# Transformer layer with dilated attention, chunked retention, gated mixing and MLP

A Trainium2 kernel in raw Bass for eight cores, and a series of changes to it. Each change is traced through the code, then its result is given.

The program records every instruction through `op` and `dma` with the tiles that it reads and writes; a scheduler with a priority heap then orders the recorded work, and semaphores carry the dependences between engines. Attention runs over three groups with windows of 128, 512 and 2048 and four heads each, and the third group combines the three partial results. Retention then runs over sixteen chunks of 128 rows through `ret_in`, `ret_mix` and `ret_norm`, with `ret_sample` handling four extra rows after chunk 1. SBUF tiles sit at hand-computed offsets, rings rotate through a few buffers of each kind, and eight PSUM banks are dealt out by small rings. Each DMA names its completion semaphore by a key, which for ring buffers is the buffer's own name.

## The inputs

The reference program's inputs, by name, type and shape, before any split over the cores:

~~~text
x_prompt: float32 [8, 2048, 1024]
x_sample: float32 [32, 1, 1024]
state_ret: float32 [1, 32, 8, 64, 128]
cache_k_w128: float32 [1, 32, 128, 4, 128]
cache_v_w128: float32 [1, 32, 128, 4, 128]
cache_k_w512: float32 [1, 32, 512, 4, 128]
cache_v_w512: float32 [1, 32, 512, 4, 128]
cache_k_w2048: float32 [1, 32, 2048, 4, 128]
cache_v_w2048: float32 [1, 32, 2048, 4, 128]
p_prompt: float32 [1, 8, 2048, 256]
p_sample: float32 [1, 32, 1, 256]
ln1_g: float32 [1, 1024]
w_in: float32 [1, 1024, 9728]
ret_gn_g: float32 [1, 1024]
w_ret_br: float32 [1, 1024, 1024]
w_att_br: float32 [1, 512, 1024]
w_out: float32 [1, 1024, 1024]
ln2_g: float32 [1, 1024]
w_up: float32 [1, 1024, 4096]
w_down: float32 [1, 4096, 1024]
w_ple: float32 [1, 256, 1024]
w_ple_gate: float32 [1, 1024, 1024]
rel_bias: float32 [32, 12]
lnf_g: float32 [1024]
~~~

## The kernel

This version passes the check below. Parts that the changes do not touch are left out, as marked.

~~~python
import math
import numpy as np
import ml_dtypes
import concourse.bass as bass
import concourse.mybir as mybir
from concourse.bass_utils import run_bass_kernel_spmd
F32 = mybir.dt.float32
BF16 = mybir.dt.bfloat16
AF = mybir.ActivationFunctionType
ALU = mybir.AluOpType
AX = mybir.AxisListType
S = 2048
NT = 2052
D = 1024
EPS = 1e-6
WINS = (128, 512, 2048)
DILS = (1, 4, 16)
NEG = -30000.0
def esize(ap):
    n = 1
    for d in ap.shape[1:]:
        n *= d
    return n
class Probe:
    def __init__(self, eng):
        self.eng = eng
        self.us = 0.0
    def matmul(self, out, lhsT=None, rhs=None, **kw):
        n = max(esize(out) / 2400.0 + 0.002, 0.077 if lhsT.shape[0] > 64 else 0.052)
        if lhsT.dtype == F32:
            n = max(4 * n, 0.3)
        self.us += n
# ... lines 33 to 50 left out
    def activation(self, out=None, in_=None, func=None, bias=0.0, scale=1.0, accum_out=None):
        self._elem(out, in_, (bias, scale))
        if accum_out is not None:
            self.us += 0.19
    def copy(self, out=None, in_=None):
        self._elem(out, in_)
    def tensor_copy(self, out=None, in_=None):
        self._elem(out, in_)
    def tensor_tensor(self, out=None, in0=None, in1=None, op=None):
        self._elem(out, in0)
        if op == ALU.pow:
            self.us += 0.15 + 0.155 * esize(out)
    def tensor_scalar(self, out=None, in0=None, scalar1=None, scalar2=None, op0=None, op1=None):
        self._elem(out, in0, (scalar1, scalar2))
    def scalar_tensor_tensor(self, out=None, in0=None, scalar=None, in1=None, op0=None, op1=None):
        self._elem(out, in0, (scalar,))
    def tensor_reduce(self, out=None, in_=None, axis=None, op=None, negate=False):
        self._elem(out, in_)
    def reciprocal(self, out=None, in_=None):
        self._elem(out, in_)
    def bn_stats(self, out=None, in_=None):
        self._elem(out, in_)
    def memset(self, ap, value):
        self._elem(ap, None)
# ... lines 75 to 133 left out
    def tile(self, name, off, nbytes):
        return self.tiles([name], off, nbytes)[0]
# ... lines 136 to 177 left out
    def op(self, fn, reads=(), writes=(), after=()):
        o = self.P.record(self, fn, reads, writes, after=after)
        p = Probe(self.name)
        fn(p)
        o.us = p.us
        return o
    def dma(self, out, in_, semkey, reads=(), writes=(), after=()):
        n = 1
        for d in out.shape:
            n *= d
        cast = out.dtype != in_.dtype
        nb = n * (2 if out.dtype == BF16 else 4)
        run = min(out.shape[-1] * (2 if out.dtype == BF16 else 4), in_.shape[-1] * (2 if in_.dtype == BF16 else 4), 32768)
        o = self.P.record(self, lambda e: e.dma_start(out=out, in_=in_), reads, writes, semkey=semkey,
                          nbytes=nb * 2 if cast else nb, after=after)
        o.us = 0.9 if self.name == "pool" else 0.12
        o.dmaus = o.nbytes * (40.0 / run + 0.05) / 16000.0
        return o
class Heap:
    def __init__(self):
        self.a = []
# ... lines 199 to 206 left out
    def pop(self):
        a = self.a
        top = a[0]
        last = a.pop()
        if a:
            a[0] = last
            i = 0
            n = len(a)
            while True:
                j = 2 * i + 1
                if j >= n:
                    break
                if j + 1 < n and a[j + 1] < a[j]:
                    j += 1
                if a[j] < a[i]:
                    a[i], a[j] = a[j], a[i]
                    i = j
                else:
                    break
        return top
DMA_LATENCY = 2.2
SEM_LATENCY = 0.12
PE_LATENCY = 0.2
# ... lines 230 to 245 left out
    def put(o):
        ready.setdefault(o.eng.name, Heap()).push((o.prio, o.i))
# ... lines 248 to 289 left out
def emit(P, order, engines, final):
# ... lines 291 to 293 left out
    def sem(key):
        if key not in sems:
            sems[key] = P.nc.semaphore(key).__enter__()
# ... lines 297 to 334 left out
CF = {}
# ... lines 336 to 339 left out
NCF = _o
NBLK = [(0, 411), (411, 411), (822, 411), (1233, 411), (1644, 408)]
UNIT_W = 512
class Ring:
    def __init__(self, items):
        self.items = items
        self.n = 0
    def next(self):
        it = self.items[self.n % len(self.items)]
        self.n += 1
        return it
def tiles_of(lo, hi):
    return range(lo // 128, (hi - 1) // 128 + 1)
# ... lines 353 to 365 left out
def build_program():
    nc = bass.Bass("TRN2", target_bir_lowering=False)
    P = Prog(nc)
    def din(name, shape, dt=F32):
        return nc.dram_tensor(name, list(shape), dt, kind="ExternalInput").ap()
    def dout(name, shape, dt=F32):
        return nc.dram_tensor(name, list(shape), dt, kind="ExternalOutput").ap()
    def dscr(name, shape, dt=F32):
        return nc.dram_tensor(name, list(shape), dt, kind="Internal").ap()
# ... lines 375 to 418 left out
    def view(name, off, nel, dt, parts=128):
        return P.mem(name, off, [parts, nel], dt)[:, :]
    def ringbuf(name, off, nel, dt, n, parts=128):
        nb = (nel * (4 if dt == F32 else 2) + 63) // 64 * 64
        out = []
        for i in range(n):
            nm = "%s%d" % (name, i)
            out.append((view(nm, off + i * nb, nel, dt, parts), P.tile(nm, off + i * nb, nb), nm))
        return Ring(out), off + n * nb
    ps = nc.psum_tensor("psum", [128, 8, 512], F32).__enter__()
    bank_t = [Tile("bank%d" % i, psum=True) for i in range(8)]
    def bank(i):
        return ps[:, i, :]
    def bankbf(i):
        return ps[:, i, :].bitcast(BF16)
    def dtile(name):
        return Tile(name)
    o = 0
    cf = view("cf_sb", o, NCF, F32)
    cf_t = P.tile("cf", o, NCF * 4)
    o += (NCF * 4 + 63) // 64 * 64
    identb = view("identb", o, 128, BF16)
    cb_t = P.tile("cb", o, 256)
# ... lines 442 to 446 left out
    gcol_t = P.tile("gcol", o, 32)
    o += 64
    g8 = view("g8", o, 128, F32, 8)
    g8_t = P.tile("g8", o, 512)
    o += 512
    C_END = (o + 63) // 64 * 64
    def smt(name, c0, n):
        return sm[:, c0:c0 + n], P.tile(name, o_sm + 4 * c0, 4 * n)
    def cfa(name, rows=128):
        a, w = CF[name]
        return cf[0:rows, a:a + w]
    identf = cfa("identf")
    nhalf = cfa("nhalf")
    OH = C_END
    OA = OH + 16 * NT
    OQ = OA + 8 * NT
    OW = OQ + 16 * NT
    OV1 = OW + 5 * 8192
    OV0 = OV1 + 16384
    OZ = OV0 + 16384
    END = P.size // 64 * 64
# ... lines 468 to 476 left out
    for g in (2, 1, 0):
        W = WINS[g]
# ... lines 479 to 489 left out
    def d2d(n=1):
        for _ in range(n):
            if d2d_left:
                a, b = d2d_left.pop(0)
                act.dma(a, b, "d2d", after=[P.ops[-1]])
    w_slots = []
    for i in range(5):
        w_slots.append((view("wi%d" % i, OW + 8192 * i, 4096, BF16), P.tile("wi%d" % i, OW + 8192 * i, 8192), "wi%d" % i))
    wring = Ring(w_slots)
    def load_in(col0):
        v, t, key = wring.next()
# ... lines 501 to 503 left out
    def load_group(g, which):
        return load_in({"q": 3072, "k": 4608, "v": 6144}[which] + 512 * g)
    OX = OQ + 16384
    gt1 = view("ln1b", OX, 1024, F32)
    gt1_t = P.tile("ln1b", OX, 4096)
    xring, o = ringbuf("xt", OX + 4096, 1024, F32, 3)
    hring, o = ringbuf("hb", OZ + 24576, 1024, BF16, 2)
    jring, o = ringbuf("jk", o, 1024, BF16, 2)
    sp.dma(gt1, ln1g[0:1, :].broadcast_to([128, D]), "c_gt", writes=[gt1_t])
    st0 = Ring([smt("st0_%d" % i, 4 * i, 4) for i in range(4)])
    def norm1(t):
        rows = 128 if t < 16 else 4
# ... lines 516 to 531 left out
        def tr(e):
# ... lines 533 to 535 left out
            return i
        pe.op(tr, reads=[hb_t, cb_t], writes=[bank_t[bi]])
        act.op(lambda e: e.copy(out=hT[:, :, t * 128:t * 128 + rows],
                                in_=bankbf(bi).rearrange("p (k c) -> p k c", k=8)[:, :, 0:rows]),
               reads=[bank_t[bi]], writes=[hT_t[t]])
    gring = Ring([0, 1, 2])
    def gemm(out, bi, pairs, reads):
        def fn(e):
# ... lines 544 to 546 left out
            return ins
        return pe.op(fn, reads=reads, writes=[bank_t[bi]])
    OT = OV1
    rbx = view("rbx", OT, 12, F32, 64)
    rbx_t = P.tile("rbx", OT, 48)
    ohg = view("ohg", OT + 64, 3 * 383, F32, 33)
    ohs = view("ohs", OT + 64 + 4608, 384, F32, 33)
    oh_t = P.tile("oh", OT + 64, 4608 + 1536)
    tv = view("tv", OT + 64 + 6144, 3 * 383, F32, 4)
    tv_t = P.tile("tv", OT + 64 + 6144, 4608)
# ... lines 557 to 559 left out
    def bias_tables():
# ... lines 561 to 563 left out
        sp.dma(ohs, ohs_d[:, :], "c_oh", writes=[oh_t])
        for g in range(3):
            b0 = gring.next()
            pe.op(lambda e, g=g, b0=b0: e.matmul(ps[0:4, b0, 0:383], lhsT=rbx[0:33, 4 * g:4 * g + 4],
                                                 rhs=ohg[:, 383 * g:383 * (g + 1)], start=True, stop=True),
                  reads=[rbx_t, oh_t], writes=[bank_t[b0]])
            act.op(lambda e, g=g, b0=b0: e.copy(out=tv[:, 383 * g:383 * (g + 1)], in_=ps[0:4, b0, 0:383]),
                   reads=[bank_t[b0]], writes=[tv_t])
            b1 = gring.next()
            pe.op(lambda e, g=g, b1=b1: e.matmul(ps[:, b1, 0:4], lhsT=ohs[:, 128 * g:128 * (g + 1)],
                                                 rhs=rbx[0:33, 4 * g:4 * g + 4], start=True, stop=True),
                  reads=[rbx_t, oh_t], writes=[bank_t[b1]])
            act.op(lambda e, g=g, b1=b1: e.copy(out=bs[:, 4 * g:4 * g + 4], in_=ps[:, b1, 0:4]),
                   reads=[bank_t[b1]], writes=[bs_t])
        for g in range(3):
            sp.dma(tvec[4 * g:4 * g + 4, :], tv[:, 383 * g:383 * (g + 1)], "c_tv", reads=[tv_t], writes=[tvec_t])
        for gh in range(12):
            sp.dma(tskew[gh, :].rearrange("(c n) -> c n", n=383), tvec[gh:gh + 1, :].broadcast_to([128, 383]),
                   "c_ts%d" % gh, reads=[tvec_t], writes=[tskew_t[gh]])
    o = OZ
    bring, o = ringbuf("bias", o, 256, F32, 2)
    sring, o = ringbuf("sc", o, 512, F32, 3)
    pring, o = ringbuf("pr", o, 512, BF16, 3)
    tring, o = ringbuf("pT", o, 512, BF16, 3)
    assert o <= OZ + 24576
    ZMID = OZ + 24576
    state = {}
    def late_rings():
        o = ZMID
        its = []
        for i in range(2):
            its.append((view("og%d" % i, o, 1560, F32), P.tile("ogl%d" % i, o, 4160), P.tile("ogs%d" % i, o + 4160, 2080), i))
            o += 6240
        state["og"] = Ring(its)
        state["kv"], o = ringbuf("kvst", o, 512, F32, 2)
        state["acc"], o = ringbuf("acc", o, 512, F32, 1)
        state["atk"], o = ringbuf("atk", o, 512, BF16, 1)
        state["kb"], o = ringbuf("kb", o, 512, BF16, 1)
        state["smq"], o = ringbuf("smq", o, 512, F32, 1)
        state["smk"], o = ringbuf("smk", o, 512, F32, 2)
        assert o <= END, (o, END)
    sslot = Ring([3, 4])
    pslot = Ring([5])
    oslot = Ring([6, 7])
    vbuf = [view("v0_", OV0, 8192, BF16).rearrange("p (t c) -> p t c", t=16),
            view("v1_", OV1, 8192, BF16).rearrange("p (t c) -> p t c", t=16)]
# ... lines 610 to 612 left out
    for i in range(2):
        qk_t.append([P.tile("qk%d_%d" % (i, j), OQ + 8192 * i + 1024 * j, 1024) for j in range(8)])
# ... lines 615 to 620 left out
    def open_v(g):
        b = g % 2
        off = (OV0, OV1)[b]
        v_t[b] = [P.tile("v%d_%d" % (b, t), off + 1024 * t, 1024) for t in range(16)]
# ... lines 625 to 630 left out
    def tm_tile(g, which, t, wv, w_t):
# ... lines 632 to 648 left out
        if which == "k" and g == 2:
            pi = pslot.next()
            def tr(e):
                for h in range(4):
                    i = e.transpose(out=bankbf(pi)[:, 128 * h:128 * (h + 1)], in_=kb[:, 128 * h:128 * (h + 1)], identity=identb)
                return i
            pe.op(tr, reads=[kb_t, cb_t], writes=[bank_t[pi]])
            act.op(lambda e: e.copy(out=kT4[:, :, 128 * t:128 * (t + 1)],
                                    in_=bankbf(pi)[:, 0:512].rearrange("p (h n) -> p h n", h=4)),
# ... lines 658 to 680 left out
    def unit(g, h, ts, Bt, B_t, og, og_t, ob):
# ... lines 682 to 684 left out
        vb = vbuf[g % 2]
        vt = v_t[g % 2]
        qT = qk[s_][:, 0:2048]
        segs = []
        co = 0
        for t in ts:
            nk = 128 if t % nb == 0 else 256
            segs.append((t, co, nk))
            co += nk
        ncol = co
        if g == 0:
            bl = sorted({t // 4 for t in ts} | {max(t - 1, 0) // 4 for t in ts})
            rd = [qk_t[s_][i] for i in bl] + [qk_t[s_][4 + i] for i in bl]
        else:
            rd = list(qk_t[s_])
        if g == 2:
            rd = list(qk_t[s_][:4]) + [state["kT4_t"][t] for t in ts]
        kT = kT4[:, h, :] if g == 2 else qk[s_][:, 2048:4096]
        sb_ = sslot.next()
        def mm_s(e):
            for (t, c, nk) in segs:
                k0 = 128 * (t + 1) - nk
                i = e.matmul(ps[:, sb_, c:c + nk], lhsT=qT[:, 128 * t:128 * (t + 1)], rhs=kT[:, k0:k0 + nk],
                             start=True, stop=True)
            return i
        pe.op(mm_s, reads=rd, writes=[bank_t[sb_]])
        sc, sc_t, _ = sring.next()
        pr, pr_t, _ = pring.next()
        i0 = ts[0] % 4
        if all(s[2] == segs[0][2] for s in segs):
            runs = [(0, len(segs), segs[0][2], 0)]
        else:
            runs = [(i, 1, s[2], s[1]) for i, s in enumerate(segs)]
        for (i, n, nk, c) in runs:
            sv = sc[:, c:c + n * nk].rearrange("p (i k) -> p i k", i=n)
            bv = Bt[:, 256 - nk:256].unsqueeze(1).broadcast_to([128, n, nk])
            dve.op(lambda e, c=c, n=n, nk=nk, sv=sv, bv=bv: e.scalar_tensor_tensor(
                out=sv, in0=ps[:, sb_, c:c + n * nk].rearrange("p (i k) -> p i k", i=n), scalar=scale, in1=bv,
                op0=ALU.mult, op1=ALU.add), reads=[bank_t[sb_], B_t], writes=[sc_t])
            dve.op(lambda e, i=i, n=n, sv=sv: e.tensor_reduce(out=og[:, i0 + i:i0 + i + n, 128], in_=sv, axis=AX.X, op=ALU.max,
                                                              negate=True), reads=[sc_t], writes=[og_t])
        for i, (t, c, nk) in enumerate(segs):
            act.op(lambda e, i=i, c=c, nk=nk: e.activation(out=pr[:, c:c + nk], in_=sc[:, c:c + nk], func=AF.Exp,
                                                           bias=og[:, i0 + i, 128:129], accum_out=og[:, i0 + i, 129:130]),
                   reads=[sc_t, og_t], writes=[pr_t, og_t])
        pi = pslot.next()
        def tr(e):
            for c in range(0, ncol, 128):
                i = e.transpose(out=bankbf(pi)[:, c:c + 128], in_=pr[:, c:c + 128], identity=identb)
            return i
        pe.op(tr, reads=[pr_t, cb_t], writes=[bank_t[pi]])
        pT, pT_t, _ = tring.next()
        dve.op(lambda e: e.tensor_copy(out=pT[:, 0:ncol], in_=bankbf(pi)[:, 0:ncol]), reads=[bank_t[pi]], writes=[pT_t])
        def mm_o(e):
            for (t, c, nk) in segs:
                ocol = 128 * (t % 4)
                for j in range(nk // 128):
                    kt = t - nk // 128 + 1 + j
                    i = e.matmul(ps[:, ob, ocol:ocol + 128], lhsT=pT[:, c + 128 * j:c + 128 * (j + 1)],
                                 rhs=vb[:, kt, 128 * h:128 * (h + 1)], start=(j == 0), stop=(j == nk // 128 - 1))
            return i
        pe.op(mm_o, reads=[pT_t] + [vt[max(t - j, 0)] for t in ts for j in range(2)], writes=[bank_t[ob]])
    def core(g, h):
        gh = 4 * g + h
        Bt, B_t = state.pop("bias%d" % gh)
        if gh + 1 < 12:
            state["bias%d" % (gh + 1)] = load_bias(gh + 1)
        for blk in range(4):
            og3, ogl_t, og_t, oi = state["og"].next()
            og4 = og3.rearrange("p (g i c) -> p g i c", g=3, i=4)
            og = og4[:, 2, :, :]
            ob = oslot.next()
            if g == 2:
                sp.dma(og3[:, 0:1040].rearrange("p (g c) -> p g c", g=2),
                       oscr[:, h].rearrange("g (p r) c -> p g (r c)", r=16)[:, :, 520 * blk:520 * blk + 520],
                       "ogl%d" % oi, reads=oscr_t[0][h] + oscr_t[1][h], writes=[ogl_t])
                unit(g, h, [4 * blk + i for i in range(4)], Bt, B_t, og, og_t, ob)
                combine(h, blk, og4, ogl_t, og_t, ob)
            else:
                unit(g, h, [4 * blk, 4 * blk + 1], Bt, B_t, og, og_t, ob)
                unit(g, h, [4 * blk + 2, 4 * blk + 3], Bt, B_t, og, og_t, ob)
                dve.op(lambda e, og=og, ob=ob: e.tensor_copy(out=og[:, :, 0:128], in_=bank(ob).rearrange("p (i c) -> p i c", i=4)),
                       reads=[bank_t[ob]], writes=[og_t])
                if g == 0:
                    dst = oscr[g, h, 512 * blk:512 * (blk + 1), :].rearrange("(i p) c -> p i c", p=128)
                else:
                    dst = oscr[g, h].rearrange("(i p r) c -> r p i c", p=128, r=4)[blk]
                sp.dma(dst, og, "ogs%d" % oi, reads=[og_t], writes=[oscr_t[g][h][blk]])
    cw, cw_t = smt("cw", 32, 64)
    def combine(h, blk, og4, ogl_t, og_t, ob):
        nm = og4[:, :, :, 128]
        dn = og4[:, :, :, 129]
        N = cw[:, 0:4]
        dd = cw[:, 4:16].rearrange("p (g i) -> p g i", g=3)
        ee = cw[:, 16:28].rearrange("p (g i) -> p g i", g=3)
        den = cw[:, 28:32]
        dve.op(lambda e: e.tensor_reduce(out=N, in_=nm.rearrange("p g i -> p i g"), axis=AX.X, op=ALU.min),
               reads=[ogl_t, og_t], writes=[cw_t])
# ... lines 783 to 789 left out
        dve.op(lambda e: e.tensor_tensor(out=ee, in0=ee, in1=den.unsqueeze(1).broadcast_to([128, 3, 4]), op=ALU.mult),
               reads=[cw_t], writes=[cw_t])
        ac, ac_t, _ = state["acc"].next()
        ak, ak_t, _ = state["atk"].next()
        for i in range(4):
# ... lines 795 to 800 left out
        for i in range(4):
            dve.op(lambda e, i=i: e.scalar_tensor_tensor(out=ak[:, 128 * i:128 * (i + 1)], in0=ps[:, ob, 128 * i:128 * (i + 1)],
                                                         scalar=ee[:, 2, i:i + 1], in1=ac[:, 128 * i:128 * (i + 1)],
                                                         op0=ALU.mult, op1=ALU.add),
                   reads=[bank_t[ob], cw_t, ac_t], writes=[ak_t])
        pi = pslot.next()
        def tr(e):
            for i in range(4):
                ins = e.transpose(out=bankbf(pi)[:, 128 * i:128 * (i + 1)], in_=ak[:, 128 * i:128 * (i + 1)], identity=identb)
            return ins
        pe.op(tr, reads=[ak_t, cb_t], writes=[bank_t[pi]])
        act.op(lambda e: e.copy(out=attT[:, h, 0:2048].rearrange("p (l r) -> p r l", r=16)[:, 4 * blk:4 * blk + 4, :],
                                in_=bankbf(pi)[:, 0:512].rearrange("p (r l) -> p r l", r=4)),
               reads=[bank_t[pi]], writes=[att_t[4 * h + blk]])
    def sample_proj(g, wq, wk, wv):
        W = WINS[g]
# ... lines 817 to 825 left out
    def sample_scores():
        for g in range(3):
            W = WINS[g]
            for b in range(4):
                qb, qb_t, qkey = state["smq"].next()
                kt, kt_t, kkey = state["smk"].next()
                sp.dma(qb, qscr[g, b:b + 1, :].broadcast_to([128, 512]), qkey, reads=[qs_t[g]], writes=[qb_t])
                sp.dma(kt, ck[g][b, 0:W:DILS[g], :], kkey, writes=[kt_t])
                sp.dma(kt[0:1, :], ks[g][b, W - 1:W, :], kkey, reads=[ksn_t[g]], writes=[kt_t])
                dve.op(lambda e, qb=qb, kt=kt: e.tensor_tensor(out=qb, in0=qb, in1=kt, op=ALU.mult),
                       reads=[qb_t, kt_t], writes=[qb_t])
                c = 16 * g + 4 * b
# ... lines 838 to 859 left out
        def tr2(e):
# ... lines 861 to 863 left out
            return ins
        pe.op(tr2, reads=[pq_t, cf_t], writes=[bank_t[b2]])
        dve.op(lambda e: e.tensor_copy(out=pT_s, in_=ps[:, b2, 0:48]), reads=[bank_t[b2]], writes=[pTs_t])
    def sample_values():
        for b in range(4):
            vts = []
            for g in range(3):
                W = WINS[g]
# ... lines 872 to 876 left out
            def mm(e, b=b, vts=vts, bi=bi):
# ... lines 878 to 882 left out
                return ins
            pe.op(mm, reads=[pTs_t] + [v[1] for v in vts], writes=[bank_t[bi]])
            dve.op(lambda e, b=b, bi=bi: e.tensor_copy(out=attT[:, :, 2048 + b:2049 + b],
                                                       in_=ps[:, bi, 0:4].unsqueeze(2)),
# ... lines 887 to 907 left out
    for g in range(3):
        G = groups[g]
# ... lines 910 to 915 left out
        if g < 2:
            N = groups[g + 1] = {}
# ... lines 918 to 920 left out
        for h in range(4):
# ... lines 922 to 929 left out
            if g < 2:
                if g == 1 and h == 0:
                    state["kT4_t"] = [P.tile("kT4_%d" % t, OQ + 16384 + 1024 * t, 1024) for t in range(16)]
# ... lines 933 to 939 left out
                    tm_tile(g + 1, which, t, *N[which])
        if g < 2:
            for which in (("q", "k") if g + 1 < 2 else ("q",)):
                for blk in range(4):
                    proj(g + 1, 0, which, blk, *N[which])
    sample_scores()
    sample_values()
    d2d(2)
    retT = view("retT", OQ, 8 * NT, BF16).rearrange("p (k n) -> p k n", k=8)
    ret_t = P.tiles(["ret%d" % t for t in range(17)], OQ, 16 * NT)
    wr = []
    for j in range(6):
        off = OW + 8192 * j if j < 5 else OV1
        v = view("wr%d" % j, off, 4096, BF16).rearrange("p (k n) -> p k n", k=8)
        t = P.tile("wr%d" % j, off, 8192)
        pool.dma(v, w_in[0:1024, 512 * j:512 * (j + 1)].rearrange("(k p) n -> p k n", p=128), "wr%d" % j, writes=[t])
        wr.append((v, t))
    OSS = END - 18432
    qkTring, o = ringbuf("qkT", OV1 + 8192, 1024, BF16, 2)
    vring, o = ringbuf("vr", o, 1024, BF16, 2)
    tring2, o = ringbuf("rt", OV0, 1024, F32, 2)
    gs2, o = ringbuf("gs", o, 1024, F32, 2)
    o = OZ
    gs1, o = ringbuf("gsx", o, 1024, F32, 1)
    gsring = Ring(gs2.items + gs1.items)
    ktring, o = ringbuf("kt", o, 864, F32, 1)
    mask = view("mk_sb", o, 1024, F32)
    mask_t = P.tile("mk", o, 4096)
    o += 4096
    qkbufs = []
    for i in range(2):
        qkbufs.append((view("qkr%d" % i, o, 1024, BF16), P.tile("qkrq%d" % i, o, 1024), P.tile("qkrk%d" % i, o + 1024, 1024)))
        o += 2048
    qkring = Ring(qkbufs)
    mTring, o = ringbuf("mT", o, 512, BF16, 3)
    S32 = view("S32", o, 512, F32)
    S32_t = [P.tile("S32_%d" % pr, o + 512 * pr, 512) for pr in range(4)]
    o += 2048
    Sbring, o = ringbuf("Sb", o, 512, BF16, 2)
    rawbufs = []
    for i in range(2):
        rawbufs.append((view("raw%d" % i, o, 1024, F32), [P.tile("raw%d_%d" % (i, h), o + 512 * h, 512) for h in range(8)]))
        o += 4096
    rawring = Ring(rawbufs)
    roring, o = ringbuf("ro", o, 1024, BF16, 2)
    assert o <= OSS, (o, OSS)
    o = OSS
    S_s = view("S_s", o, 2048, F32)
    Ss_t = [P.tile("S_s%d" % pr, o + 2048 * pr, 2048) for pr in range(4)]
    o += 8192
    kmsk = view("kmsk", o, 2048, BF16)
    kmsk_t = P.tile("kmsk", o, 4096)
    o += 4096
    qsT = view("qsT", o, 512, F32)
    qsT_t = P.tile("qsT", o, 2048)
    o += 2048
    hpad = view("hpad", o, 1024, BF16).rearrange("p (k n) -> p k n", k=8)
    hpad_t = P.tile("hpad", o, 2048)
    o += 2048
    assert o <= END, (o, END)
    Ss4 = S_s.rearrange("p (a b v) -> p a b v", a=4, b=4)
    sp.dma(mask, mk_d[:, :], "c_mk", writes=[mask_t])
    sp.dma(g8, gng.rearrange("(k p) -> k p", p=128), "c_gnb", writes=[g8_t])
    pe.op(lambda e: e.transpose(out=ps[:, 3, 0:8], in_=g8, identity=identf[0:8, 0:8]), reads=[g8_t, cf_t], writes=[bank_t[3]])
    act.op(lambda e: e.copy(out=gcol, in_=ps[:, 3, 0:8]), reads=[bank_t[3]], writes=[gcol_t])
    for e2 in range(2):
        for pr in range(4):
            sp.dma(Ss4[64 * e2:64 * e2 + 64, pr, :, :], st_in.rearrange("b (a two) d v -> two a d b v", two=2)[e2, pr],
                   "c_ss%d%d" % (e2, pr), writes=[Ss_t[pr]])
    dve.op(lambda e: e.memset(S32, 0.0), writes=S32_t)
    rst = Ring([(sm[:, 128 * i:128 * i + 112], [P.tile("rst%d_%d" % (i, h), o_sm + 512 * i + 24 * h, 24) for h in range(8)],
                 P.tile("rsx%d" % i, o_sm + 512 * i + 192, 256)) for i in range(2)])
    gam = cfa("gamC")
    gam1 = cfa("gam1")
    gE = cfa("gE")
    bd = cfa("bd")
    trslot = Ring([3])
    suslot = Ring([4, 5])
    def swap(ap):
        return ap.rearrange("p (h t f) -> p h t f", h=8, t=2)[:, :, ::-1, :]
    def ret_in(c):
        B = {}
        kt, kt_t, key = ktring.next()
        sp.dma(kt, rk_d[c, :, :], key, writes=[kt_t])
        B["v"], B["v_t"], _ = vring.next()
        B["gs"], B["gs_t"], _ = gsring.next()
        B["qk"], B["q_t"], B["k_t"] = qkring.next()
        if c < 16:
            lh = lambda k: hT[:, k, c * 128:c * 128 + 128]
            lh_t = hT_t[c]
        else:
            lh = lambda k: hpad[:, k, :]
            lh_t = hpad_t
        for j in range(6):
            bi = gring.next()
            gemm(bank(bi), bi, [(lh(k), wr[j][0][:, k, :]) for k in range(8)], [wr[j][1], lh_t])
            src = bank(bi)
            if j < 2:
                if j == 0:
                    ct = kt[:, 0:32].unsqueeze(1).unsqueeze(1).broadcast_to([128, 8, 2, 32])
                    st = kt[:, 32:96].rearrange("p (t f) -> p t f", t=2).unsqueeze(1).broadcast_to([128, 8, 2, 32])
                else:
                    ct = kt[:, 96:352].rearrange("p (h f) -> p h f", h=8).unsqueeze(2).broadcast_to([128, 8, 2, 32])
                    st = kt[:, 352:864].rearrange("p (h t f) -> p h t f", h=8, t=2)
                t2, t2_t, _ = tring2.next()
                a = t2[:, 0:512].rearrange("p (h t f) -> p h t f", h=8, t=2)
                b = t2[:, 512:1024].rearrange("p (h t f) -> p h t f", h=8, t=2)
                dve.op(lambda e, a=a, src=src, ct=ct: e.tensor_tensor(
                    out=a, in0=src.rearrange("p (h t f) -> p h t f", h=8, t=2), in1=ct, op=ALU.mult),
                    reads=[bank_t[bi], kt_t], writes=[t2_t])
                dve.op(lambda e, b=b, src=src, st=st: e.tensor_tensor(out=b, in0=swap(src), in1=st, op=ALU.mult),
                       reads=[bank_t[bi], kt_t, t2_t], writes=[t2_t])
                dst, d_t = (B["qk"][:, 512 * j:512 * (j + 1)], (B["q_t"], B["k_t"])[j])
                if c == 16 and j == 0:
                    dst, d_t = t2[:, 0:512], t2_t
                    B["qf"], B["qf_t"] = dst, d_t
                pool.op(lambda e, t2=t2, dst=dst: e.tensor_tensor(out=dst, in0=t2[:, 0:512], in1=t2[:, 512:1024], op=ALU.add),
                        reads=[t2_t], writes=[d_t])
            elif j < 4:
                act.op(lambda e, j=j, src=src: e.copy(out=B["v"][:, 512 * (j - 2):512 * (j - 1)], in_=src),
                       reads=[bank_t[bi]], writes=[B["v_t"]])
            else:
                act.op(lambda e, j=j, src=src: e.activation(out=B["gs"][:, 512 * (j - 4):512 * (j - 3)], in_=src, func=AF.Silu),
                       reads=[bank_t[bi]], writes=[B["gs_t"]])
            if j == 3 and c < 16:
                ti = trslot.next()
                def tr(e):
                    for i in range(8):
                        ins = e.transpose(out=bankbf(ti)[:, 128 * i:128 * (i + 1)], in_=B["qk"][:, 128 * i:128 * (i + 1)],
                                          identity=identb)
                    return ins
                pe.op(tr, reads=[B["q_t"], B["k_t"], cb_t], writes=[bank_t[ti]])
                B["qkT"], B["qkT_t"], _ = qkTring.next()
                act.op(lambda e: e.copy(out=B["qkT"], in_=bankbf(ti)), reads=[bank_t[ti]], writes=[B["qkT_t"]])
        return B
    prev_S = [None]
    def ret_mix(c, B):
# ... lines 1077 to 1080 left out
        def sco(e):
# ... lines 1082 to 1085 left out
            return ins
        pe.op(sco, reads=[B["qkT_t"]], writes=[bank_t[sb[0]], bank_t[sb[1]]])
        mT, mT_t = [], []
        for e2 in range(2):
            m_, m_t, _ = mTring.next()
            m_ = m_.rearrange("p (a n) -> p a n", a=4)
            mT.append(m_)
            mT_t.append(m_t)
            dve.op(lambda e, e2=e2, m_=m_: e.tensor_tensor(out=m_, in0=bank(sb[e2]).rearrange("p (a n) -> p a n", a=4),
                                                           in1=mk[:, e2], op=ALU.mult),
                   reads=[bank_t[sb[e2]], mask_t], writes=[m_t])
        ub = suslot.next()
        def upd(e):
# ... lines 1099 to 1131 left out
    def ret_norm(c, B):
        s, sh_t, s_t = rst.next()
        raw, raw_t = rawring.next()
        raw4 = raw.rearrange("p (a e n) -> p a e n", a=4, e=2)
        for e2 in range(2):
            act.op(lambda e, e2=e2: e.copy(out=raw4[:, :, e2, :], in_=bank(6 + e2).rearrange("p (a n) -> p a n", a=4)),
                   reads=[bank_t[6 + e2]], writes=[raw_t[2 * pr + e2] for pr in range(4)])
        for e2 in range(2):
            for pr in range(4):
                h = 2 * pr + e2
                dve.op(lambda e, h=h: e.bn_stats(out=s[:, 6 * h:6 * h + 6], in_=raw[:, 128 * h:128 * (h + 1)]),
                       reads=[raw_t[h]], writes=[sh_t[h]])
        st = s[:, 0:48].rearrange("p (h c) -> p h c", h=8)
        ms, df, m2, tt = (s[:, 48 + 8 * i:56 + 8 * i] for i in range(4))
        rs, nb = s[:, 80:88], s[:, 88:96]
        dve.op(lambda e: e.tensor_tensor(out=df, in0=st[:, :, 1], in1=st[:, :, 4], op=ALU.subtract), reads=sh_t, writes=[s_t])
        if c < 16:
            dve.op(lambda e: e.scalar_tensor_tensor(out=tt, in0=st[:, :, 2], scalar=1.0 / 128, in1=gE, op0=ALU.mult, op1=ALU.add),
                   reads=sh_t + [cf_t], writes=[s_t])
        else:
            dve.op(lambda e: e.tensor_scalar(out=tt, in0=st[:, :, 2], scalar1=1.0 / 128, scalar2=EPS, op0=ALU.mult, op1=ALU.add),
                   reads=sh_t, writes=[s_t])
        dve.op(lambda e: e.scalar_tensor_tensor(out=tt, in0=st[:, :, 5], scalar=1.0 / 128, in1=tt, op0=ALU.mult, op1=ALU.add),
               reads=sh_t + [s_t], writes=[s_t])
        dve.op(lambda e: e.tensor_tensor(out=df, in0=df, in1=df, op=ALU.mult), reads=[s_t], writes=[s_t])
        dve.op(lambda e: e.scalar_tensor_tensor(out=tt, in0=df, scalar=0.25, in1=tt, op0=ALU.mult, op1=ALU.add),
               reads=[s_t], writes=[s_t])
        pool.op(lambda e: e.tensor_tensor(out=rs, in0=tt, in1=nhalf, op=ALU.pow), reads=[s_t, cf_t], writes=[s_t])
        dve.op(lambda e: e.tensor_tensor(out=ms, in0=st[:, :, 1], in1=st[:, :, 4], op=ALU.add), reads=sh_t, writes=[s_t])
        dve.op(lambda e: e.scalar_tensor_tensor(out=nb, in0=ms, scalar=-0.5, in1=rs, op0=ALU.mult, op1=ALU.mult),
               reads=[s_t], writes=[s_t])
        for h in range(8):
            hs = slice(128 * h, 128 * (h + 1))
            act.op(lambda e, h=h, hs=hs: e.activation(out=raw[:, hs], in_=raw[:, hs], func=AF.Identity, scale=rs[:, h:h + 1],
                                                      bias=nb[:, h:h + 1]), reads=[s_t], writes=[raw_t[h]])
        ro, ro_t, _ = roring.next()
        pool.op(lambda e: e.tensor_tensor(out=ro, in0=raw, in1=B["gs"], op=ALU.mult),
                reads=raw_t + [B["gs_t"]], writes=[ro_t])
        ti = trslot.next()
        def tr(e):
            for h in range(8):
                ins = e.transpose(out=bankbf(ti)[:, 128 * h:128 * (h + 1)], in_=ro[:, 128 * h:128 * (h + 1)], identity=identb)
            return ins
        pe.op(tr, reads=[ro_t, cb_t], writes=[bank_t[ti]])
        src = bankbf(ti).rearrange("p (k c) -> p k c", k=8)
        if c < 16:
            act.op(lambda e: e.copy(out=retT[:, :, c * 128:c * 128 + 128], in_=src), reads=[bank_t[ti]], writes=[ret_t[c]])
        else:
            act.op(lambda e: e.copy(out=retT[:, :, 2048:2052], in_=src[:, :, 0:128:32]), reads=[bank_t[ti]], writes=[ret_t[c]])
    def ret_sample():
        dve.op(lambda e: e.memset(hpad.rearrange("p k n -> p (k n)"), 0.0), writes=[hpad_t])
        dve.op(lambda e: e.tensor_copy(out=hpad[:, :, 0:128:32], in_=hT[:, :, 2048:2052]), reads=[hT_t[16], hpad_t], writes=[hpad_t])
        B = ret_in(16)
        ti = trslot.next()
        def tq(e):
            for a in range(4):
                ins = e.transpose(out=ps[:, ti, 128 * a:128 * (a + 1)], in_=B["qf"][:, 128 * a:128 * (a + 1)], identity=identf)
            return ins
        pe.op(tq, reads=[B["qf_t"], cf_t], writes=[bank_t[ti]])
        act.op(lambda e: e.copy(out=qsT, in_=bank(ti)), reads=[bank_t[ti]], writes=[qsT_t])
        for b in range(4):
            dve.op(lambda e, b=b: e.tensor_scalar(out=kmsk[:, 512 * b:512 * (b + 1)], in0=B["qk"][:, 512:1024],
                                                  scalar1=bd[:, b:b + 1], scalar2=None, op0=ALU.mult),
                   reads=[B["k_t"], cf_t], writes=[kmsk_t])
        for pr in range(4):
            ub = suslot.next()
            def upd(e, pr=pr, ub=ub):
                for b in range(4):
                    for e2 in range(2):
                        h = 2 * pr + e2
                        ins = e.matmul(ps[64 * e2:64 * e2 + 64, ub, 128 * b:128 * (b + 1)],
                                       lhsT=kmsk[:, 512 * b + 64 * h:512 * b + 64 * (h + 1)],
                                       rhs=B["v"][:, 128 * h:128 * (h + 1)], start=True, stop=True)
                return ins
            pe.op(upd, reads=[kmsk_t, B["v_t"]], writes=[bank_t[ub]])
            dve.op(lambda e, pr=pr, ub=ub: e.scalar_tensor_tensor(
                out=Ss4[:, pr], in0=Ss4[:, pr], scalar=gam1[:, pr:pr + 1],
                in1=bank(ub).rearrange("p (b v) -> p b v", b=4), op0=ALU.mult, op1=ALU.add),
                reads=[bank_t[ub], cf_t], writes=[Ss_t[pr]])
        for e2 in range(2):
            for pr in range(4):
                sp.dma(sts.rearrange("b (a two) d v -> two a d b v", two=2)[e2, pr], Ss4[64 * e2:64 * e2 + 64, pr, :, :],
                       "c_so%d%d" % (e2, pr), reads=[Ss_t[pr]])
        def outs(e):
            for pr in range(4):
                for e2 in range(2):
                    for b in range(4):
                        ins = e.matmul(ps[32 * b:32 * b + 32, 6 + e2, 128 * pr:128 * (pr + 1)],
                                       lhsT=qsT[64 * e2:64 * e2 + 64, 128 * pr + 32 * b:128 * pr + 32 * b + 32],
                                       rhs=Ss4[64 * e2:64 * e2 + 64, pr, b, :], start=True, stop=True,
                                       tile_position=(64 * e2, 32 * b))
            return ins
        pe.op(outs, reads=[qsT_t] + Ss_t, writes=[bank_t[6], bank_t[7]])
        ret_norm(16, B)
    B = ret_in(0)
    for c in range(16):
        ret_mix(c, B)
        N = ret_in(c + 1) if c < 15 else None
        ret_norm(c, B)
        B = N
        d2d(1)
        if c == 1:
            ret_sample()
    mixT = view("mixT", OW, 8 * NT, BF16).rearrange("p (k n) -> p k n", k=8)
    T1OFF = [OSS, OV0, OV0 + 6144]
    RBOFF = [OSS + 14336, OV0 + 12288]
    wab = view("wab", OSS + 6144, 4096, BF16).rearrange("p (k n) -> p k n", k=4)
    t1_t = [None, None, None]
    rbv = [view("rbf%d" % i, RBOFF[i], 1024, F32).rearrange("p (k n) -> p k n", k=8) for i in range(2)]
    rb_t = [None, None]
    def load_t1(f):
        s_ = f % 3
        i = f % 2
        if t1_t[s_] is None:
            t1_t[s_] = [P.tile("t1w%d_%d" % (s_, w_), T1OFF[s_] + 2048 * w_, 2048) for w_ in range(3)]
        if rb_t[i] is None:
            rb_t[i] = P.tile("rbf%d" % i, RBOFF[i], 4096)
        sp.dma(rbv[i], w_rb[0:1024, 128 * f:128 * f + 128].rearrange("(k p) n -> p k n", p=128), "rbf%d" % i, writes=[rb_t[i]])
        for wi, c0 in ((0, 7680), (1, 8704)):
            pool.dma(t1v[s_][wi], w_in[0:1024, c0 + 128 * f:c0 + 128 * f + 128].rearrange("(k p) n -> p k n", p=128),
                     "t1w%d_%d" % (s_, wi), writes=[t1_t[s_][wi]])
# ... lines 1253 to 1257 left out
    wab_t = P.tile("wab", OSS + 6144, 8192)
# ... lines 1259 to 1263 left out
    load_t1(2)
    bring8 = Ring(list(range(8)))
    wo = [view("wo%d" % i, OZ + 4160 + 8192 * i, 4096, BF16).rearrange("p (k n) -> p k n", k=8) for i in range(2)]
    wo_t = [P.tile("wo%d" % i, OZ + 4160 + 8192 * i, 8192) for i in range(2)]
    OX2 = OZ + 4160 + 16384
    x2ring, o = ringbuf("xr", OV1 + 8192, 1024, F32, 2)
    o = OX2
    ln2b = view("ln2b", o, 1024, F32)
    ln2_t = P.tile("ln2b", o, 4096)
    o += 4096
    h2ring, o = ringbuf("h2r", o, 1024, BF16, 2)
    assert o <= OSS, (o, OSS)
    sp.dma(ln2b, ln2g[0:1, :].broadcast_to([128, D]), "c_ln2", writes=[ln2_t])
    for i in range(2):
        pool.dma(wo[i], w_o[:, 512 * i:512 * (i + 1)].rearrange("(k p) n -> p k n", p=128), "wo%d" % i, writes=[wo_t[i]])
    for f in range(8):
# ... lines 1280 to 1282 left out
        for bi, (t0, w) in enumerate(NBLK):
            ts = slice(t0, t0 + w)
            tl = list(tiles_of(t0, t0 + w))
            ht = [hT_t[t] for t in tl]
            b = [bring8.next() for _ in range(4)]
            gemm(ps[:, b[0], 0:w], b[0], [(v_gr[:, k, :], hT[:, k, ts]) for k in range(8)], [wts[0]] + ht)
            gemm(ps[:, b[1], 0:w], b[1], [(v_ga[:, k, :], hT[:, k, ts]) for k in range(8)], [wts[1]] + ht)
            gemm(ps[:, b[2], 0:w], b[2], [(v_rb[:, k, :], retT[:, k, ts]) for k in range(8)], [wts[2]] + [ret_t[t] for t in tl])
            gemm(ps[:, b[3], 0:w], b[3], [(wab[:, k, 128 * f:128 * (f + 1)], attT[:, k, ts]) for k in range(4)],
                 [wab_t] + att_t)
            s1, s1_t, _ = sgring.next()
# ... lines 1294 to 1302 left out
            dve.op(lambda e, s2=s2, m2=m2, b=b, w=w: e.tensor_tensor(out=m2[:, 0:w], in0=ps[:, b[3], 0:w], in1=s2[:, 0:w], op=ALU.mult),
                   reads=[bank_t[b[3]], s2_t], writes=[m2_t])
            dve.op(lambda e, m1=m1, m2=m2, f=f, ts=ts, w=w: e.tensor_tensor(out=mixT[:, f, ts], in0=m1[:, 0:w], in1=m2[:, 0:w], op=ALU.add),
                   reads=[m1_t, m2_t], writes=[mix_t[bi]])
        if f + 3 < 8:
# ... lines 1308 to 1315 left out
    def open_x1(t):
        off = OA + 4096 * t if t < 12 else OV1 + 4096 * (t - 12)
        x1_t[t] = P.tile("xb%d" % t, off, 4096)
    h2T = view("h2T", OH, 8 * NT, BF16).rearrange("p (k n) -> p k n", k=8)
    h2_t = P.tiles(["h2T%d" % t for t in range(17)], OH, 16 * NT)
    OWM = [OSS, OSS + 8192] + [OW + 8192 * i for i in range(4)]
# ... lines 1322 to 1324 left out
    def load_m(src):
        i = mlp_n[0] % 6
        mlp_n[0] += 1
        if mlp_t[i] is None:
            mlp_t[i] = P.tile("wm%d" % i, OWM[i], 8192)
# ... lines 1330 to 1333 left out
    def load_up(j):
        return load_m(w_up[:, 512 * j:512 * (j + 1)])
    def load_dn(j):
        return load_m(w_dn[512 * j:512 * (j + 1), :])
# ... lines 1338 to 1387 left out
    ORT = [OV0 + 4096, OZ + 4160]
# ... lines 1389 to 1392 left out
    OP = OZ + 20608
# ... lines 1394 to 1396 left out
    wpl_t = P.tile("wpl", OP + 8256, 4096)
# ... lines 1398 to 1465 left out
    lnf_t = P.tile("lnfb", OH, 4096)
# ... lines 1467 to 1523 left out
    def put(name, arr):
        o, w = CF[name]
        cfm[:, o:o + w] = arr
# ... lines 1527 to 1595 left out
_CACHE = {}
def kernel(**inputs):
# ... lines 1598 to 1602 left out
    R = res.results
# ... lines 1604 to 1617 left out
~~~

## The check

Each version is built for the chip and then run in the instruction-level simulator with its race detector on. The run must end, and the outputs must be finite and agree with the reference within bounds. A version can fail by a data race (a PSUM bank conflict among them), a semaphore race, a deadlock, NaN or inf, wrong values, a read of memory that it has not written, or a refusal by the build. The simulator fills memory that was never written with NaN and refuses most reads of bytes that still belong to an earlier tile.

## Change 1, to the kernel above

~~~diff
--- before.py
+++ after.py
@@ -958,11 +958,9 @@
     qkTring, o = ringbuf("qkT", OV1 + 8192, 1024, BF16, 2)
     vring, o = ringbuf("vr", o, 1024, BF16, 2)
     tring2, o = ringbuf("rt", OV0, 1024, F32, 2)
-    gs2, o = ringbuf("gs", o, 1024, F32, 2)
+    gsring, o = ringbuf("gs", o, 1024, F32, 2)
     o = OZ
-    gs1, o = ringbuf("gsx", o, 1024, F32, 1)
-    gsring = Ring(gs2.items + gs1.items)
-    ktring, o = ringbuf("kt", o, 864, F32, 1)
+    ktring, o = ringbuf("kt", o, 864, F32, 2)
     mask = view("mk_sb", o, 1024, F32)
     mask_t = P.tile("mk", o, 4096)
     o += 4096
@@ -971,7 +969,7 @@
         qkbufs.append((view("qkr%d" % i, o, 1024, BF16), P.tile("qkrq%d" % i, o, 1024), P.tile("qkrk%d" % i, o + 1024, 1024)))
         o += 2048
     qkring = Ring(qkbufs)
-    mTring, o = ringbuf("mT", o, 512, BF16, 3)
+    mTring, o = ringbuf("mT", o, 512, BF16, 4)
     S32 = view("S32", o, 512, F32)
     S32_t = [P.tile("S32_%d" % pr, o + 512 * pr, 512) for pr in range(4)]
     o += 2048
@@ -1005,7 +1003,7 @@
     for e2 in range(2):
         for pr in range(4):
             sp.dma(Ss4[64 * e2:64 * e2 + 64, pr, :, :], st_in.rearrange("b (a two) d v -> two a d b v", two=2)[e2, pr],
-                   "c_ss%d%d" % (e2, pr), writes=[Ss_t[pr]])
+                   "c_ss%d" % e2, writes=[Ss_t[pr]])
     dve.op(lambda e: e.memset(S32, 0.0), writes=S32_t)
     rst = Ring([(sm[:, 128 * i:128 * i + 112], [P.tile("rst%d_%d" % (i, h), o_sm + 512 * i + 24 * h, 24) for h in range(8)],
                  P.tile("rsx%d" % i, o_sm + 512 * i + 192, 256)) for i in range(2)])
@@ -1211,7 +1209,7 @@
         for e2 in range(2):
             for pr in range(4):
                 sp.dma(sts.rearrange("b (a two) d v -> two a d b v", two=2)[e2, pr], Ss4[64 * e2:64 * e2 + 64, pr, :, :],
-                       "c_so%d%d" % (e2, pr), reads=[Ss_t[pr]])
+                       "c_so%d" % e2, reads=[Ss_t[pr]])
         def outs(e):
             for pr in range(4):
                 for e2 in range(2):
~~~

The change cuts the gs ring from three buffers to two, gives kt a second and mT a fourth, and lets the four pr transfers of each half share c_ss0, c_ss1, c_so0 and c_so1. Two things are to be checked: whether each gs buffer keeps its chunk's values until ret_norm reads them, ret_sample included, and whether every wait on a shared semaphore identifies the transfer it needs.

The gs ring deals its buffers in call order: `ret_in(0)` takes 0, `ret_in(1)` takes 1, `ret_in(2)` takes 0, `ret_in(16)` inside `ret_sample` takes 1, and `ret_in(3)` takes 0 again. At c = 2, `N = ret_in(c + 1) if c < 15 else None` precedes `ret_norm(c, B)`. Chunk 3's Silu therefore replaces chunk 2's values before `in1=B["gs"]` reads them. That is a fault, but it shows only when outputs are compared, after the run.

The S_s loads come earlier. The four loads with e2 = 0 each add 16 to c_ss0, 64 in all, and none depends on another. The load with e2 = 1, pr = 0 also lists `writes=[Ss_t[pr]]`, so sp waits for the first load by c_ss0 >= 16.

By then other e2 = 0 loads can be in flight. The Trainium skill's DMA page says that two DMAs in flight on one semaphore can fill each other's count. Sixteen therefore does not identify the pr = 0 load, and the wait is a semaphore race.

Verdict: it fails with a semaphore race.

Result: the version failed with a semaphore race.

~~~text
SemaphoreRace: SP (I-6036) waits for semaphore $153 c_ss0 >= 16, which can be met by SP (I-5994) (incremented it to 16) and also by SP (I-6035) (incremented it to 48): on hardware the wait may pass after either.
~~~

## Change 2, to the kernel above

~~~diff
--- before.py
+++ after.py
@@ -1223,12 +1223,10 @@
             return ins
         pe.op(outs, reads=[qsT_t] + Ss_t, writes=[bank_t[6], bank_t[7]])
         ret_norm(16, B)
-    B = ret_in(0)
     for c in range(16):
+        B = ret_in(c)
         ret_mix(c, B)
-        N = ret_in(c + 1) if c < 15 else None
         ret_norm(c, B)
-        B = N
         d2d(1)
         if c == 1:
             ret_sample()
~~~

The change calls ret_in(c) at the top of each pass of the chunk loop, where the kernel called ret_in(c + 1) between ret_mix(c) and ret_norm(c). Two things are to be checked: whether every ring buffer and PSUM bank taken by ret_in(c) is free of pending uses by chunk c - 1, and whether ret_sample, now run before ret_in(2), leaves the state that chunk 2 needs intact.

Each pass now records `B = ret_in(c)`, `ret_mix(c, B)` and `ret_norm(c, B)` in turn. The last use of chunk c - 1's gate, `in1=B["gs"]`, is thus recorded before `ret_in(c)` takes from gsring (three buffers), qkring, vring or qkTring (two each), and the declared reads and writes order the reuse. The gemms rotate over banks 0, 1 and 2. Bank 3 of trslot is emptied by the copy into retT, with `reads=[bank_t[ti]]`, before the next chunk's transposes write it. Banks 6 and 7 are in neither ring. The first place holds.

`ret_sample` already stood between `ret_norm(1)` and `ret_mix(2)`; only `ret_in(2)` moves, to after it. It writes S_s, kmsk, qsT and hpad, and neither it nor the `ret_in` and `ret_norm` that it calls touches S32 or Sbring. Each `ret_in` takes two tring2 buffers, so `B["qf"]` sits in buffer 0 and is transposed before `ret_in(2)` takes that buffer. Chunk 2's q, k, v and gate are made afterwards, where `ret_sample` cannot overwrite them. Calls 0 to 15 each still occur once.

Verdict: it passes the check.

Result: the version passed the check.

## Change 3, to the kernel above

~~~diff
--- before.py
+++ after.py
@@ -1005,7 +1005,7 @@
     for e2 in range(2):
         for pr in range(4):
             sp.dma(Ss4[64 * e2:64 * e2 + 64, pr, :, :], st_in.rearrange("b (a two) d v -> two a d b v", two=2)[e2, pr],
-                   "c_ss%d%d" % (e2, pr), writes=[Ss_t[pr]])
+                   "c_ss%d" % e2, writes=[Ss_t[pr]])
     dve.op(lambda e: e.memset(S32, 0.0), writes=S32_t)
     rst = Ring([(sm[:, 128 * i:128 * i + 112], [P.tile("rst%d_%d" % (i, h), o_sm + 512 * i + 24 * h, 24) for h in range(8)],
                  P.tile("rsx%d" % i, o_sm + 512 * i + 192, 256)) for i in range(2)])
@@ -1211,7 +1211,7 @@
         for e2 in range(2):
             for pr in range(4):
                 sp.dma(sts.rearrange("b (a two) d v -> two a d b v", two=2)[e2, pr], Ss4[64 * e2:64 * e2 + 64, pr, :, :],
-                       "c_so%d%d" % (e2, pr), reads=[Ss_t[pr]])
+                       "c_so%d" % e2, reads=[Ss_t[pr]])
         def outs(e):
             for pr in range(4):
                 for e2 in range(2):
~~~

The change names the semaphores of the S_s loads and of the sts stores by e2 alone, so four transfers share each of c_ss0, c_ss1, c_so0 and c_so1. Two things are to be checked: whether a wait for one Ss_t[pr] on c_ss0 or c_ss1 proves that this load has landed, and whether a wait on c_so0 or c_so1 before S_s memory is reused proves that the right store has finished.

The loads run with e2 outermost. For e2 = 0 the four pr loads write Ss_t[0] to Ss_t[3], and each adds 16 to c_ss0, so it climbs to 64. None of the four depends on another, so several can be in flight. The load with e2 = 1, pr = 0 again lists `writes=[Ss_t[pr]]`, so sp holds it until the e2 = 0 load of Ss_t[0] is done, by c_ss0 >= 16.

The Trainium skill's DMA page says that the engines of a DMA finish independently and that a second DMA on the same semaphore can fill the count. With 64 rows each load uses 16 engines, so eight engines finishing both pr = 0 and pr = 1 already give 16. The wait does not prove that pr = 0 has landed. The two halves are different partitions, yet the dve update of `Ss4[:, pr]` needs both, by counts that are shared in the same way.

c_so0 and c_so1 also take four stores each, a second fault. Those stores lie in `ret_sample`, after the loads, so the race on c_ss0 comes first.

Verdict: it fails with a semaphore race.

Result: the version failed with a semaphore race.

~~~text
SemaphoreRace: SP (I-6012) waits for semaphore $152 c_ss0 >= 16, which can be met by SP (I-5966) (incremented it to 16) and also by SP (I-5967) (incremented it to 32): on hardware the wait may pass after either.
~~~
